# A change to a kernel

A Trainium2 kernel in raw Bass for eight cores. Each change is traced through the code before it is run; then its result is given, and at the end why.

## The inputs

From the reference program:

~~~python
D_MODEL = 1024
BATCH = 8
SEQ = 4096
DEPTH = 1
GLA_HEADS = 4
GLA_DK = 128
GLA_DV = 256
GLA_QK_W = GLA_HEADS * GLA_DK
GLA_V_W = GLA_HEADS * GLA_DV
GATE_RANK = 16
GATE_NORM = 16.0
CHUNK = 64
CONV_W = 1024
CONV_WIDTH = 3
MIX_W = GLA_V_W + CONV_W
SPLITS = [GLA_QK_W, GLA_QK_W, GLA_V_W, GLA_V_W, GATE_RANK, GATE_RANK,
          CONV_W, CONV_W, CONV_W, CONV_W]
IN_W = sum(SPLITS)
EPS = 1e-6
def setup_inputs(seed: int = 0) -> dict:
    key = jax.random.key(seed)
    ks = jax.random.split(key, 14)
    nrm = lambda k_, shp, sc: jax.random.normal(k_, shp, jnp.float32) * sc
    return {
        "x": nrm(ks[0], (BATCH, SEQ, D_MODEL), 1.0),
        "norm_g": 1.0 + nrm(ks[1], (DEPTH, D_MODEL), 0.02),
        "w_in": nrm(ks[2], (DEPTH, D_MODEL, IN_W), D_MODEL ** -0.5),
        "w_gk_f": nrm(ks[3], (DEPTH, GATE_RANK, GLA_QK_W), GATE_RANK ** -0.5),
        "b_gk_f": nrm(ks[4], (DEPTH, GLA_QK_W), 0.1),
        "w_gk_b": nrm(ks[5], (DEPTH, GATE_RANK, GLA_QK_W), GATE_RANK ** -0.5),
        "b_gk_b": nrm(ks[6], (DEPTH, GLA_QK_W), 0.1),
        "gla_norm_g": 1.0 + nrm(ks[7], (DEPTH, GLA_DV), 0.02),
        "conv_w": nrm(ks[8], (DEPTH, CONV_WIDTH, CONV_W), CONV_WIDTH ** -0.5),
        "conv_b": nrm(ks[9], (DEPTH, CONV_W), 0.02),
        "w_out": nrm(ks[10], (DEPTH, MIX_W, D_MODEL), MIX_W ** -0.5),
        "final_g": 1.0 + nrm(ks[11], (D_MODEL,), 0.02),
    }
~~~

## The kernel

This version passes the check below. Parts that the changes do not touch are left out, as marked.

~~~python
import numpy as np
from contextlib import ExitStack
import concourse.bass as bass
import concourse.mybir as mybir
from concourse.bass_utils import run_bass_kernel_spmd
F32 = mybir.dt.float32
BF16 = mybir.dt.bfloat16
I16 = mybir.dt.int16
AF = mybir.ActivationFunctionType
ALU = mybir.AluOpType
D = 1024
KC = 8
NH = 4
IN_W = 7200
EPS = 1e-6
OQ, OK_, OV, OZA, OLR, OB, OC, OH, OZC = 0, 512, 1024, 2048, 3072, 3104, 4128, 5152, 6176
QSCALE = 128.0 ** -0.5
CONV_OFF = (OH, OC, OZC, OB)
CONV_BANK = (2, 3, 0, 1)
def build(S=4096):
    NT = S // 128
    NG = S // 512
    UNITS = KC * NG
    U_END = (NG, 3 * NG, 5 * NG, 8 * NG)
    nc = bass.Bass("TRN2", target_bir_lowering=False, dynamic_dma_scratch_size=8192)
    x_d = nc.dram_tensor("x", [S, D], F32, kind="ExternalInput").ap()
    norm_g_d = nc.dram_tensor("norm_g", [D], F32, kind="ExternalInput").ap()
    w_in_d = nc.dram_tensor("w_in", [D, IN_W], F32, kind="ExternalInput").ap()
    w_gk_f_d = nc.dram_tensor("w_gk_f", [16, 512], F32, kind="ExternalInput").ap()
    b_gk_f_d = nc.dram_tensor("b_gk_f", [512], F32, kind="ExternalInput").ap()
    w_gk_b_d = nc.dram_tensor("w_gk_b", [16, 512], F32, kind="ExternalInput").ap()
    b_gk_b_d = nc.dram_tensor("b_gk_b", [512], F32, kind="ExternalInput").ap()
    gng_d = nc.dram_tensor("gla_norm_g", [256], F32, kind="ExternalInput").ap()
    conv_w_d = nc.dram_tensor("conv_w", [3, D], F32, kind="ExternalInput").ap()
    conv_b_d = nc.dram_tensor("conv_b", [D], F32, kind="ExternalInput").ap()
    w_out_d = nc.dram_tensor("w_out", [2048, D], F32, kind="ExternalInput").ap()
    final_g_d = nc.dram_tensor("final_g", [D], F32, kind="ExternalInput").ap()
    out_d = nc.dram_tensor("out", [S, D], F32, kind="ExternalOutput").ap()
    yT_d = nc.dram_tensor("yT_scratch", [16, 128, S], BF16, kind="Internal").ap()
    t2_d = nc.dram_tensor("t2_scratch", [NH, NG, 128, 1024], F32, kind="Internal").ap()
# ... lines 41 to 44 left out
    fills = [0] * 8
    def number(bank, key):
        fills[bank] += 1
        fill_no[key] = (bank, fills[bank])
    def first_part(h, n):
        lo, hi = 4 * U_END[h], 4 * U_END[h + 1]
        if n < 0:
            return lo
        return min(hi, lo + 2 + n * (hi - lo - 2) // (NT - 1))
    for t in range(NT):
        number(4 + t % 2, ("x", t))
    for g in range(NG):
        number(6, ("lr", g))
        for part in range(4):
            number(CONV_BANK[part], ("conv", 4 * g + part))
    for h in range(NH):
        for j in range(NG + 1):
            if j == 0 and h:
                number(6, ("Y", h * 16 - 1))
            if j < NG:
                r = h * NG + j
                number(0, ("gkf", r))
                number(1, ("gkb", r))
                number(2, ("q", r))
                number(3, ("k", r))
                number(4, ("vz_hi", r))
                number(6, ("vz_lo", r))
            if j:
                r = h * NG + j - 1
                number(0, ("T", r))
                number(1, ("A0", r))
                if j == NG and h < NH - 1:
                    for p in range(first_part(h, -1), first_part(h, 0)):
                        number(CONV_BANK[p % 4], ("conv", p))
                number(0, ("S_hi", r))
                number(1, ("A1", r))
                number(0, ("S_lo", r))
        for n in range(NT):
            if n < NT - 1:
                number(7, ("S", h * NT + n))
            if h < NH - 1:
                for p in range(first_part(h, n), first_part(h, n + 1)):
                    number(CONV_BANK[p % 4], ("conv", p))
            number(4 + n % 2, ("O", h * NT + n))
            if n % 2 and n >= 3:
                number(6, ("Y", h * 16 + (n - 3) // 2))
    number(6, ("Y", NH * 16 - 1))
    for t in range(NT):
        for half in range(2):
            number(2 * (t % 2) + half, ("out", 2 * t + half))
    with ExitStack() as st:
        def sb(name, shape, dt, stack=st, side=None):
            return stack.enter_context(nc.sbuf_tensor(name, shape, dt, side=side))
        def sem(name):
            return st.enter_context(nc.semaphore(name))
        ps = st.enter_context(nc.psum_tensor("ps", [128, 8, 512], F32))
        psh = ps.bitcast(BF16)
        ident = sb("ident", [128, 128], BF16, side="right")
        pmask = sb("pmask", [128, 2, 128], BF16, side="right")
        rm = sb("rm", [128, 512], F32, side="right")
        gcol = sb("gcol", [128, KC], F32, side="right")
        gngc = sb("gngc", [128, 2], F32, side="right")
# ... lines 107 to 114 left out
        Dall = sb("Dall", [128, 2, NT], F32, side="right")
        junk_o = sb("junk_o", [128, 256], BF16, side="right")
        T = [sb("T%d" % i, [128, 256], F32, side="right") for i in range(2)]
        with ExitStack() as p1:
            gexp = sb("gexp", [128, KC, 128], F32, p1, "right")
            junk_x = sb("junk_x", [128, D], BF16, p1, "right")
            xt = [sb("xt%d" % i, [128, D], F32, p1, "right") for i in range(6)]
            xn = [sb("xn%d" % i, [128, D], BF16, p1, "right") for i in range(4)]
        v = sb("v", [128, NT, 256], BF16, side="right")
        sbs = sb("sbs", [128, NT, 256], BF16, side="right")
        qf = sb("qf", [128, S], BF16, side="right")
        qb = sb("qb", [128, S], BF16, side="right")
        ktokf = sb("ktokf", [128, NT, 128], BF16, side="right")
        attm = sb("attm", [128, NT, 128], BF16, side="right")
        with ExitStack() as p4:
            yt = [None, None]
            yt[1] = sb("yt1", [128, 16, 512], BF16, p4)
            yt[0] = sb("yt0", [128, 16, 512], BF16, p4)
            wo = sb("wo", [128, 16, D], BF16, p4)
            r4 = [sb("r4_%d" % i, [128, D], F32, p4) for i in range(3)]
            fg = sb("fg", [128, D], F32, p4)
            x4 = [sb("x4_%d" % i, [128, D], F32, p4) for i in range(3)]
        hT = sb("hT", [128, NG, KC, 512], BF16)
        wc = [sb("wc%d" % i, [128, KC, 4, 128], BF16) for i in range(2)]
        wq = sb("wq", [128, KC, 128], BF16)
        wk = sb("wk", [128, KC, 128], BF16)
        wvz = sb("wvz", [128, KC, 512], BF16)
        with ExitStack() as p5:
            junk_r = sb("junk_r", [128, D], BF16, p5)
        u = [sb("u%d" % i, [128, 514], F32) for i in range(3)]
        ystg = [sb("ystg%d" % i, [128, 2, 512], BF16) for i in range(2)]
        t2r = [sb("t2r%d" % i, [128, 4, 256], F32) for i in range(2)]
        kf = sb("kf", [128, 512], BF16)
        kb = sb("kb", [128, 512], BF16)
        ktokb = sb("ktokb", [128, 4, 128], BF16)
        with ExitStack() as pr:
            sp = sb("sp", [128, 2, 512], F32, pr)
            cum = sb("cum", [128, 2, 512], F32, pr)
            E = sb("E", [128, 2, 512], F32, pr)
            Ei = sb("Ei", [128, 2, 512], F32, pr)
            sg = [sb("sg%d" % i, [128, 2, 256], F32, pr) for i in range(2)]
        with ExitStack() as pf:
            hcs = [sb("hcs%d" % i, [128, 512], F32, pf) for i in range(2)]
            sgz = [sb("sgz%d" % i, [128, 512], F32, pf) for i in range(3)]
            t1 = [sb("t1_%d" % i, [128, 512], F32, pf) for i in range(2)]
            yc = [sb("yc%d" % i, [128, 512], BF16, pf) for i in range(2)]
            sf = [sb("sf%d" % i, [128, 256], BF16, pf) for i in range(4)]
            ytok = [sb("ytok%d" % i, [128, 256], BF16, pf) for i in range(4)]
        with ExitStack() as py:
            y3 = sb("y3", [128, 2, S], BF16, py)
        wst = [r4[0], r4[1], r4[2], fg]
        def wo_at(c):
            return (4, 0, 12, 8)[c // 4] + c % 4
        full_s = [sem("bank%d_filled" % b) for b in range(8)]
        free_s = [sem("bank%d_evacuated" % b) for b in range(8)]
        s_cst, s_ld, s_wg, s_wlr = sem("const_set"), sem("const_loaded"), sem("wg_loaded"), sem("wlr_loaded")
        s_nb, s_gexp = sem("nbias_done"), sem("gexp_done")
        s_x = [sem("x_loaded%d" % i) for i in range(6)]
        s_ss, s_ln, s_rstd, s_xn = sem("sumsq_done"), sem("ln_done"), sem("rstd_done"), sem("xn_done")
        s_wc = [[sem("wc%d_%d_loaded" % (i, j)) for j in range(4)] for i in range(2)]
        s_wq, s_wk, s_wvz = sem("wq_loaded"), sem("wk_loaded"), sem("wvz_loaded")
        s_sgz, s_halo = sem("sgz_steps"), sem("halo_done")
        s_ta, s_tb, s_tc, s_yc = sem("tap1_done"), sem("tap0_done"), sem("tap2_done"), sem("yc_done")
        s_ycst = [sem("yc_stored%d" % i) for i in range(2)]
        s_sp, s_cum, s_E, s_Ei, s_D = sem("sp_done"), sem("cum_done"), sem("E_done"), sem("Ei_done"), sem("Dall_done")
        s_v, s_sg, s_att = sem("v_done"), sem("sg_steps"), sem("att_f_copied")
        s_To, s_sbs, s_sf = sem("odd_bwd_state_done"), sem("sbs_done"), sem("sf_done")
# ... lines 182 to 191 left out
        def full(key):
            bank, no = fill_no[key]
            return full_s[bank], no
        def free(key):
            bank, no = fill_no[key]
            return free_s[bank], no
        def halos_of(i):
            c, g = divmod(i, NG)
            return 16 * c + (2 * g + 3 if g < NG - 1 else 16)
        def stat_cols(i):
            o = 4 * (i % 16)
            return stat[:, o:o + 1], stat[:, o + 1:o + 2], stat[:, o + 2:o + 3]
        def tile_cols(t):
            o = 4 * (t % 4)
            return stat_t[:, o:o + 1], stat_t[:, o + 1:o + 2], stat_t[:, o + 2:o + 3]
        def odd_states(h, n):
            return h * (NT // 2 - 1) + (NT - 1 - n) // 2 + 1
        def group_of(r):
            return NG - 1 - r % NG
        with nc.Block() as block:
            @block.tensor
            def _(e):
                def before(key):
                    bank, no = fill_no[key]
                    if no > 1:
                        e.wait_ge(free_s[bank], no - 1)
                    return bank
                def conv_part(p):
                    i, part = divmod(p, 4)
                    c, g = divmod(i, NG)
                    b = before(("conv", p))
                    if g == 0:
                        e.wait_ge(s_wc[c % 2][part], 16 * (c // 2 + 1))
                    if c == 0 and part == 0:
                        e.wait_ge(*free(("x", 4 * g + 2)))
                        e.wait_ge(*free(("x", 4 * g + 3)))
                    for k in range(KC):
                        ins = e.matmul(ps[:, b, :], lhsT=wc[c % 2][:, k, part, :], rhs=hT[:, g, k, :],
                                       start=(k == 0), stop=(k == KC - 1))
                    ins.then_inc(full_s[b], 1)
# ... lines 232 to 241 left out
                for t in range(NT):
# ... lines 243 to 247 left out
                    if t >= 4:
                        if t % 4 == 0:
                            lowrank(t // 4 - 1)
                        conv_part(t - 4)
                lowrank(NG - 1)
                for p in range(4 * NG - 4, 4 * NG):
                    conv_part(p)
                for h in range(NH):
                    hc = slice(h * 128, (h + 1) * 128)
                    def gates(r):
                        tok = slice(group_of(r) * 512, (group_of(r) + 1) * 512)
                        if r == 0:
                            e.wait_ge(s_wg, 32)
                            e.wait_ge(*free(("lr", NG - 1)))
                        b = before(("gkf", r))
                        e.matmul(ps[:, b, :], lhsT=wg[:, 0, hc], rhs=lrT[:, tok], start=True, stop=True).then_inc(full_s[b], 1)
                        b = before(("gkb", r))
                        e.matmul(ps[:, b, :], lhsT=wg[:, 1, hc], rhs=lrT[:, tok], start=True, stop=True).then_inc(full_s[b], 1)
                    def q_proj(r):
                        b = before(("q", r))
                        if r % NG == 0:
                            e.wait_ge(s_wq, 16 * (h + 1))
                        for k in range(KC):
                            ins = e.matmul(ps[:, b, :], lhsT=wq[:, k, :], rhs=hT[:, group_of(r), k, :], start=(k == 0), stop=(k == KC - 1))
                        ins.then_inc(full_s[b], 1)
                    def k_proj(r):
                        b = before(("k", r))
                        if r % NG == 0:
                            e.wait_ge(s_wk, 16 * (h + 1))
                        for k in range(KC):
                            ins = e.matmul(ps[:, b, :], lhsT=wk[:, k, :], rhs=hT[:, group_of(r), k, :], start=(k == 0), stop=(k == KC - 1))
                        ins.then_inc(full_s[b], 1)
# ... lines 280 to 312 left out
                    def bwd_products(which, r):
                        b = before((which, r))
                        n0 = 4 * group_of(r) + (3 if which == "S_hi" else 1)
                        e.wait_ge(*free(("T", r)))
                        e.wait_ge(s_v, 2 * r + (1 if which == "S_hi" else 2))
                        for j in range(2):
                            n = n0 - j
                            if n:
                                ins = e.matmul(ps[:, b, j * 256:(j + 1) * 256], lhsT=ktokb[:, n % 4, :], rhs=v[:, n, :],
                                               start=True, stop=True)
                        ins.then_inc(full_s[b], 1)
                    def y_transposes(m):
                        b = before(("Y", m))
                        for j2 in range(2):
                            e.wait_ge(*free(("O", 2 * m + j2)))
                        for j2 in range(2):
                            for j in range(2):
                                ins = e.transpose(psh[:, b, j * 256 + j2 * 128:j * 256 + (j2 + 1) * 128],
                                                  ytok[(2 * m + j2) % 4][:, j * 128:(j + 1) * 128], ident[:])
                        ins.then_inc(full_s[b], 1)
                    r0 = h * NG
                    gates(r0)
                    q_proj(r0)
                    k_proj(r0)
                    if h:
                        y_transposes(16 * h - 1)
                    vz_proj("vz_hi", r0)
                    vz_proj("vz_lo", r0)
                    for r in range(r0 + 1, r0 + NG):
                        gates(r)
                        vz_proj("vz_hi", r)
                        key_transposes(r - 1)
                        scores("A0", r - 1)
                        q_proj(r)
                        bwd_products("S_hi", r - 1)
                        scores("A1", r - 1)
                        k_proj(r)
                        bwd_products("S_lo", r - 1)
                        vz_proj("vz_lo", r)
                    r = r0 + NG - 1
                    key_transposes(r)
                    scores("A0", r)
                    if h < NH - 1:
                        conv_part(4 * U_END[h])
                    bwd_products("S_hi", r)
                    scores("A1", r)
                    if h < NH - 1:
                        conv_part(4 * U_END[h] + 1)
                    bwd_products("S_lo", r)
                    def fwd_product(n):
# ... lines 363 to 366 left out
                    def chunk_out(n):
                        i = h * NT + n
                        ch = slice(n * 128, (n + 1) * 128)
                        b = before(("O", i))
                        if n == 0:
                            e.wait_ge(*free(("vz_hi", h * NG + NG - 1)))
                            e.wait_ge(*free(("A1", h * NG + NG - 1)))
                            e.wait_ge(s_sbs, (NT - 1) * (h + 1))
                        e.matmul(ps[:, b, 0:256], lhsT=attm[:, n, :], rhs=v[:, n, :], start=True, stop=False)
                        if n:
                            if n < NT - 1:
                                e.matmul(ps[:, b, 0:256], lhsT=qb[:, ch], rhs=sbs[:, n, :], start=False, stop=False)
                            e.wait_ge(s_sf, h * (NT - 1) + n)
                            e.matmul(ps[:, b, 0:256], lhsT=qf[:, ch], rhs=sf[n % 4][:], start=False, stop=True).then_inc(full_s[b], 1)
                        else:
                            e.matmul(ps[:, b, 0:256], lhsT=qb[:, ch], rhs=sbs[:, n, :], start=False, stop=True).then_inc(full_s[b], 1)
                    def slot(n):
                        if n < NT - 1:
                            fwd_product(n)
                        if h < NH - 1:
                            for p in range(first_part(h, n), first_part(h, n + 1)):
                                conv_part(p)
                        chunk_out(n)
                        if n % 2 and n >= 3:
                            y_transposes(16 * h + (n - 3) // 2)
                    if h < NH - 1:
                        for n in range(NT):
                            slot(n)
                def out_mm(t, half, cs):
                    g, tt = t // 4, t % 4
                    key = ("out", 2 * t + half)
                    if cs[0] == 8:
                        before(key)
                    if cs[0] == 8 and tt == 0 and half == 0:
                        e.wait_ge(s_yt[g % 2], 64 * (g // 2 + 1))
                    b = fill_no[key][0]
                    for c in cs:
                        if t == 0 and half == 0 and c in (8, 12):
                            e.wait_ge(s_wol[(c - 8) // 4], 16)
                        if t == 0 and half == 0 and c == 0:
                            e.wait_ge(s_wos, 8)
                        if c in (6, 7):
# ... lines 409 to 415 left out
                EARLY = list(range(8, 16)) + list(range(6))
                LATE = [6, 7]
                def out_late(t, half):
                    e.wait_ge(*free(("Y", 16 * (NH - 1) + t // 2)))
                    out_mm(t, half, LATE)
# ... lines 421 to 431 left out
                for t in range(2, NT):
                    for half in range(2):
# ... lines 434 to 437 left out
                        elif n == NT:
                            y_transposes(16 * NH - 1)
                        n += 1
            @block.scalar
            def _(e):
                def rms_rstd(i, src, n_elems, junk_ap):
# ... lines 444 to 448 left out
                    e.activation(out=rstd, in_=lnv, func=AF.Exp, scale=-0.5).then_inc(s_rstd, 1)
                def conv_part(p):
                    i, part = divmod(p, 4)
                    if part == 0:
                        e.wait_ge(*full(("conv", p)))
                        if i >= 2:
                            e.wait_ge(*free(("conv", 4 * (i - 2) + 1)))
                        e.activation(out=hcs[i % 2][:], in_=ps[:, CONV_BANK[0], :], func=AF.Copy).then_inc(free_s[CONV_BANK[0]], 1)
                    elif part == 2:
                        s = sgz[i % 3]
                        e.wait_ge(*full(("conv", p)))
                        if i >= 3:
                            e.wait_ge(s_yc, i - 2)
                        e.activation(out=s[:], in_=ps[:, CONV_BANK[2], :], func=AF.Exp, scale=-1.0).then_inc(s_sgz, 1)
                        e.wait_ge(s_sgz, 3 * i + 1)
                        e.activation(out=s[:], in_=s[:], func=AF.Ln, bias=1.0, scale=1.0).then_inc(s_sgz, 1)
                        e.wait_ge(s_sgz, 3 * i + 2)
                        e.activation(out=s[:], in_=s[:], func=AF.Exp, scale=-1.0).then_inc(s_sgz, 1)
                for t in range(NT):
                    e.wait_ge(s_x[t % 6], 16 * (t // 6 + 1))
                    rms_rstd(t, xt[t % 6][:], D, junk_x[:])
                    if t >= 6:
                        conv_part(t - 6)
                    if t >= 6 and t % 4 == 2:
                        g = t // 4 - 1
                        e.wait_ge(*full(("lr", g)))
                        e.activation(out=lrT[:, g * 512:(g + 1) * 512], in_=ps[0:32, 6, :], func=AF.Copy).then_inc(free_s[6], 1)
                for p in range(NT - 6, NT - 4):
                    conv_part(p)
                e.wait_ge(*full(("lr", NG - 1)))
                e.activation(out=lrT[:, S - 512:S], in_=ps[0:32, 6, :], func=AF.Copy).then_inc(free_s[6], 1)
                for p in range(NT - 4, NT):
                    conv_part(p)
                e.wait_ge(s_nb, 1)
                def gate_sp(r):
                    h = r // NG
                    e.wait_ge(*full(("gkf", r)))
                    if r % NG == 0:
                        e.wait_ge(*free(("conv", 4 * (U_END[h] - 1) + 1)))
                    if r:
                        e.wait_ge(s_cum, 2 * r)
                    e.activation(out=sp[:, 0, :], in_=ps[:, 0, :], func=AF.Exp, bias=nbias[:, h:h + 1], scale=-1.0).then_inc(free_s[0], 1)
                    e.wait_ge(*full(("gkb", r)))
                    e.activation(out=sp[:, 1, :], in_=ps[:, 1, :], func=AF.Exp, bias=nbias[:, 4 + h:5 + h], scale=-1.0).then_inc(free_s[1], 1)
                    e.wait_ge(*free(("gkf", r)))
                    e.wait_ge(*free(("gkb", r)))
                    e.activation(out=sp[:], in_=sp[:], func=AF.Ln, bias=1.0, scale=1.0).then_inc(s_sp, 1)
                def decays(r):
                    h = r // NG
                    e.wait_ge(s_cum, 2 * (r + 1))
                    if r:
                        e.wait_ge(*free(("q", r - 1)))
                        e.wait_ge(s_D, 2 * r)
                    e.activation(out=E[:], in_=cum[:], func=AF.Exp, scale=-1.0 / 16).then_inc(s_E, 1)
                    if r:
                        e.wait_ge(*free(("k", r - 1)))
                    if r % NG == 0:
                        for i in range(2):
                            e.wait_ge(s_ycst[i], 8 * U_END[h])
                    e.activation(out=Ei[:], in_=cum[:], func=AF.Exp, scale=1.0 / 16).then_inc(s_Ei, 1)
                def vz_evac(which, r):
                    b, g = (4 if which == "vz_hi" else 6), group_of(r)
                    t0 = 4 * g + (2 if which == "vz_hi" else 0)
                    i = 2 * r + (0 if which == "vz_hi" else 1)
                    s = sg[i % 2]
                    e.wait_ge(*full((which, r)))
                    e.activation(out=v[:, t0:t0 + 2, :], in_=ps[:, b:b + 2, 0:256], func=AF.Copy).then_inc(s_v, 1)
                    e.activation(out=s[:], in_=ps[:, b:b + 2, 256:512], func=AF.Exp, scale=-1.0).then_inc(s_sg, 1)
                    e.wait_ge(s_sg, 3 * i + 1)
                    e.activation(out=s[:], in_=s[:], func=AF.Ln, bias=1.0, scale=1.0).then_inc(s_sg, 1)
                    e.wait_ge(s_sg, 3 * i + 2)
                    e.activation(out=s[:], in_=s[:], func=AF.Exp, scale=-1.0).then_inc(s_sg, 1)
                def score_copy(which, r):
                    n = 4 * group_of(r) + (2 if which == "A1" else 0)
                    e.wait_ge(*full((which, r)))
                    e.activation(out=attm[:, n:n + 2, :], in_=ps[:, 1, 0:256].rearrange("p (j t) -> p j t", j=2), func=AF.Copy).then_inc(s_att, 1)
                def out_rstd(i):
                    e.wait_ge(*full(("O", i)))
                    rms_rstd(NT + i, ps[:, 4 + i % 2, 0:256], 256, junk_o[:])
                for h in range(NH):
                    r0 = h * NG
                    if h:
                        out_rstd(h * NT - 1)
                    gate_sp(r0)
                    decays(r0)
                    vz_evac("vz_hi", r0)
                    for r in range(r0 + 1, r0 + NG):
                        gate_sp(r)
                        vz_evac("vz_lo", r - 1)
# ... lines 538 to 540 left out
                        score_copy("A1", r - 1)
                    r = r0 + NG - 1
                    vz_evac("vz_lo", r)
                    score_copy("A0", r)
                    if h < NH - 1:
                        conv_part(4 * U_END[h])
                    score_copy("A1", r)
                    if h < NH - 1:
                        e.wait_ge(*free(("k", r)))
                        e.wait_ge(s_D, 2 * (r + 1))
                        for n in range(NT):
                            if n:
                                out_rstd(h * NT + n - 1)
                            for p in range(first_part(h, n), first_part(h, n + 1)):
                                conv_part(p)
                def tile_rstd(t):
                    for half in range(2):
# ... lines 558 to 578 left out
            def _(e):
                def conv_part(p):
                    i, part = divmod(p, 4)
                    b = CONV_BANK[part]
                    s = sgz[i % 3]
                    if part:
                        e.wait_ge(*full(("conv", p)))
                    if part == 1:
                        e.wait_ge(*free(("conv", p - 1)))
                        e.tensor_tensor(out=u[i % 3][:, 1:513], in0=ps[:, b, :], in1=hcs[i % 2][:], op=ALU.mult).then_inc(free_s[b], 1)
                    elif part == 2:
                        e.wait_ge(s_sgz, 3 * i + 3)
                        e.tensor_tensor(out=s[:], in0=ps[:, b, :], in1=s[:], op=ALU.mult).then_inc(free_s[b], 1)
                    elif part == 3:
                        e.wait_ge(*free(("conv", p - 1)))
                        e.tensor_tensor(out=s[:], in0=ps[:, b, :], in1=s[:], op=ALU.mult).then_inc(free_s[b], 1)
                        if i % NG:
                            conv_taps(i - 1)
                        if i % NG == NG - 1:
                            conv_taps(i)
                def conv_taps(i):
# ... lines 600 to 606 left out
                    e.scalar_tensor_tensor(out=t[:], in0=w[:, 2:514], scalar=cw[:, 2, c:c + 1], in1=t[:],
                                           op0=ALU.mult, op1=ALU.add).then_inc(s_tc, 1)
                e.wait_ge(s_ld, 96)
                e.tensor_scalar(out=nbias[:], in0=nbias[:], scalar1=-1.0, scalar2=None, op0=ALU.mult).then_inc(s_nb, 1)
                e.wait_ge(s_cst, 4)
                for c in range(KC):
                    e.tensor_scalar(out=gexp[:, c, :], in0=gexp[:, c, :], scalar1=gcol[:, c:c + 1], scalar2=None,
                                    op0=ALU.mult).then_inc(s_gexp, 1)
                e.wait_ge(s_gexp, KC)
                for t in range(NT):
                    e.wait_ge(*full(("x", t)))
                    e.tensor_tensor(out=hT[:, t // 4, :, (t % 4) * 128:(t % 4 + 1) * 128],
                                    in0=psh[:, 4 + t % 2, :].rearrange("p (c t) -> p c t", c=KC),
                                    in1=gexp[:], op=ALU.mult).then_inc(free_s[4 + t % 2], 1)
                    if t >= 5:
                        conv_part(t - 5)
                for p in range(NT - 5, NT):
                    conv_part(p)
                def scans(r):
                    e.wait_ge(s_sp, r + 1)
                    if r % NG == 0:
                        e.wait_ge(s_yc, U_END[r // NG])
                    if r:
                        e.wait_ge(s_Ei, r)
                    e.tensor_tensor_scan(out=cum[:, 0, :], data0=rm[:], data1=sp[:, 0, :], initial=0.0,
                                         op0=ALU.mult, op1=ALU.add).then_inc(s_cum, 1)
                    e.tensor_tensor_scan(out=cum[:, 1, ::-1], data0=rm[:], data1=sp[:, 1, ::-1], initial=0.0,
                                         op0=ALU.mult, op1=ALU.add).then_inc(s_cum, 1)
                def q_decays(r):
                    tok = slice(group_of(r) * 512, (group_of(r) + 1) * 512)
                    e.wait_ge(*full(("q", r)))
                    e.wait_ge(s_E, r + 1)
                    e.scalar_tensor_tensor(out=qf[:, tok], in0=ps[:, 2, :], scalar=QSCALE, in1=E[:, 0, :], op0=ALU.mult, op1=ALU.mult)
                    e.scalar_tensor_tensor(out=qb[:, tok], in0=ps[:, 2, :], scalar=QSCALE, in1=E[:, 1, :],
                                           op0=ALU.mult, op1=ALU.mult).then_inc(free_s[2], 1)
                def k_decays(r):
                    e.wait_ge(*full(("k", r)))
                    e.wait_ge(s_Ei, r + 1)
                    e.tensor_tensor(out=kf[:], in0=ps[:, 3, :], in1=Ei[:, 0, :], op=ALU.mult)
                    e.tensor_tensor(out=kb[:], in0=ps[:, 3, :], in1=Ei[:, 1, :], op=ALU.mult).then_inc(free_s[3], 1)
                def key_copies(r):
                    g = group_of(r)
                    e.wait_ge(*full(("T", r)))
                    e.tensor_copy(out=ktokb[:], in_=psh[:, 0, 0:512].rearrange("p (j d) -> p j d", j=4))
                    e.tensor_copy(out=ktokf[:, 4 * g:4 * g + 4, :],
                                  in_=psh[:, 0, 512:1024].rearrange("p (j d) -> p j d", j=4)).then_inc(free_s[0], 1)
                def score_merge(which, r):
                    n = 4 * group_of(r) + (2 if which == "A1" else 0)
                    e.wait_ge(s_att, 2 * r + (2 if which == "A1" else 1))
                    e.copy_predicated(out=attm[:, n:n + 2, :], mask=pmask[:].bitcast(I16),
                                      data=ps[:, 1, 256:512].rearrange("p (j t) -> p j t", j=2)).then_inc(free_s[1], 1)
                def z_gate(which, r):
                    g = group_of(r)
                    b, j = (4, 2) if which == "vz_hi" else (6, 0)
                    i = 2 * r + (0 if which == "vz_hi" else 1)
                    e.wait_ge(s_sg, 3 * i + 3)
                    if which == "vz_hi" and g < NG - 2:
                        e.wait_ge(s_t2st[g % 2], 16 * (3 * (r // NG) + (NG - 1 - g) // 2))
                    e.tensor_tensor(out=t2r[g % 2][:, j:j + 2, :], in0=ps[:, b:b + 2, 256:512], in1=sg[i % 2][:], op=ALU.mult).then_inc(free_s[b], 1)
                def bwd_states(which, r):
                    h, g = r // NG, group_of(r)
                    n0 = 4 * g + (3 if which == "S_hi" else 1)
                    e.wait_ge(*full((which, r)))
                    for j in range(2):
                        n = n0 - j
                        if n == 0:
                            continue
                        done = h * (NT - 1) + (NT - 1 - n)
                        src = ps[:, 0, j * 256:(j + 1) * 256]
                        last = (s_To, free_s[0])[j if n > 1 else 1]
                        if n == NT - 1:
                            if h:
                                e.wait_ge(s_sf, h * (NT - 1))
                            e.tensor_copy(out=T[n % 2][:], in_=src).then_inc(last, 1)
                            continue
                        if n <= NT - 3:
                            e.wait_ge(s_sbs, done - 1)
                        if j:
                            e.wait_ge(s_To, odd_states(h, n + 1))
                        else:
                            e.wait_ge(*free(("S_hi", r) if which == "S_lo" else ("S_lo", r - 1)))
                            e.wait_ge(s_D, 2 * (r + 1))
                        e.scalar_tensor_tensor(out=T[n % 2][:], in0=T[(n + 1) % 2][:], scalar=Dall[:, 1, n + 1:n + 2],
                                               in1=src, op0=ALU.mult, op1=ALU.add).then_inc(last, 1)
                def y_evac(m):
                    h, m1 = divmod(m, 16)
                    g = m1 // 2
                    i = h * NG + g
                    e.wait_ge(*full(("Y", m)))
                    src = psh[:, 6, 0:512].rearrange("p (j t) -> p j t", j=2)
                    if h == NH - 1:
                        e.tensor_copy(out=y3[:, :, m1 * 256:(m1 + 1) * 256], in_=src).then_inc(free_s[6], 1)
                    else:
                        if m1 % 2 == 0 and i >= 2:
                            e.wait_ge(s_yst[i % 2], 16 * (i // 2))
                        e.tensor_copy(out=ystg[i % 2][:, :, (m1 % 2) * 256:(m1 % 2 + 1) * 256], in_=src).then_inc(free_s[6], 1)
                def fwd_state(h, n):
                    i = h * NT + n
                    e.wait_ge(*full(("S", i)))
                    if n == 0:
                        e.wait_ge(s_sbs, (NT - 1) * (h + 1))
                        e.tensor_copy(out=T[0][:], in_=ps[:, 7, 0:256]).then_inc(free_s[7], 1)
                        return
                    if n >= 2:
                        e.wait_ge(s_sf, h * (NT - 1) + n - 1)
                    e.wait_ge(*free(("S", i - 1)))
                    e.scalar_tensor_tensor(out=T[n % 2][:], in0=T[(n + 1) % 2][:], scalar=Dall[:, 0, n - 1:n],
                                           in1=ps[:, 7, 0:256], op0=ALU.mult, op1=ALU.add).then_inc(free_s[7], 1)
                def y_gate(i):
                    h, n = divmod(i, NT)
                    g = n // 4
                    e.wait_ge(s_rstd, NT + i + 1)
                    if n % 4 == 0 and g >= 2:
                        e.wait_ge(s_t2ld[g % 2], 16 * (3 * h + g // 2))
                    if i >= 4:
                        e.wait_ge(*full(("Y", (i - 4) // 2)))
                    e.scalar_tensor_tensor(out=ytok[i % 4][:], in0=ps[:, 4 + i % 2, 0:256], scalar=stat_cols(NT + i)[2],
                                           in1=t2r[g % 2][:, n % 4, :], op0=ALU.mult, op1=ALU.mult).then_inc(free_s[4 + i % 2], 1)
                e.wait_ge(s_cst, 9)
                for h in range(NH):
                    r0 = h * NG
                    if h:
                        y_evac(16 * h - 2)
                        y_gate(h * NT - 1)
                    scans(r0)
                    if h:
                        y_evac(16 * h - 1)
                    q_decays(r0)
                    k_decays(r0)
                    z_gate("vz_hi", r0)
                    for r in range(r0 + 1, r0 + NG):
                        scans(r)
                        key_copies(r - 1)
                        score_merge("A0", r - 1)
                        z_gate("vz_lo", r - 1)
                        q_decays(r)
                        bwd_states("S_hi", r - 1)
                        k_decays(r)
                        bwd_states("S_lo", r - 1)
                        z_gate("vz_hi", r)
                        score_merge("A1", r - 1)
                    r = r0 + NG - 1
                    key_copies(r)
                    score_merge("A0", r)
                    z_gate("vz_lo", r)
                    bwd_states("S_hi", r)
                    score_merge("A1", r)
                    if h < NH - 1:
                        conv_part(4 * U_END[h] + 1)
                    bwd_states("S_lo", r)
                    if h < NH - 1:
                        for n in range(NT):
                            if n < NT - 1:
                                fwd_state(h, n)
                            p0, p1 = first_part(h, n), first_part(h, n + 1)
                            for p in range(p0, p1):
                                conv_part(p)
                                if p == p0 and n:
                                    y_gate(h * NT + n - 1)
                            if p0 == p1 and n:
                                y_gate(h * NT + n - 1)
                            if n % 2 == 0 and n >= 4:
                                y_evac(16 * h + (n - 4) // 2)
                def slot(n):
                    if n < NT - 1:
                        fwd_state(NH - 1, n)
                    if n:
                        y_gate((NH - 1) * NT + n - 1)
                    if n % 2 == 0 and n >= 4:
                        y_evac(16 * (NH - 1) + (n - 4) // 2)
                def resid(t, half):
                    hs = slice(half * 512, (half + 1) * 512)
                    if half == 0:
                        e.wait_ge(s_x4[t % 3], 16 * (t // 3 + 1))
                        if t >= 3:
                            e.wait_ge(s_out[t % 3], 16 * (t // 3))
                    e.wait_ge(*full(("out", 2 * t + half)))
                    b = 2 * (t % 2) + half
                    e.tensor_tensor(out=r4[t % 3][:, hs], in0=ps[:, b, :], in1=x4[t % 3][:, hs], op=ALU.add).then_inc(free_s[b], 1)
                def final(t):
                    e.wait_ge(s_trstd, t + 1)
# ... lines 788 to 815 left out
            def _(e):
# ... lines 817 to 846 left out
                e.dma_start(out=wg[16:32, 1, :], in_=w_gk_b_d).then_inc(s_wg, 16)
                def conv_part(p):
                    i, part = divmod(p, 4)
                    c, g = divmod(i, NG)
                    if part == 1:
                        e.wait_ge(*free(("conv", p)))
                        w = u[i % 3]
                        if g:
                            prev = u[(i - 1) % 3]
                            e.tensor_copy(out=w[:, 0:1], in_=prev[:, 512:513]).then_inc(s_halo, 1)
                            e.tensor_copy(out=prev[:, 513:514], in_=w[:, 1:2]).then_inc(s_halo, 1)
                        else:
                            e.memset(w[:, 0:1], 0.0).then_inc(s_halo, 1)
                        if g == NG - 1:
                            e.memset(w[:, 513:514], 0.0).then_inc(s_halo, 1)
                        if i >= 2:
                            e.wait_ge(s_yc, i - 1)
                        e.tensor_scalar(out=t1[i % 2][:], in0=w[:, 1:513], scalar1=cw[:, 1, c:c + 1], scalar2=cb[:, c:c + 1],
                                        op0=ALU.mult, op1=ALU.add).then_inc(s_ta, 1)
                    elif part == 3:
                        if g:
                            conv_end(i - 1)
                        if g == NG - 1:
                            conv_end(i)
                def conv_end(i):
                    e.wait_ge(s_tc, i + 1)
                    if i >= 2:
                        e.wait_ge(s_ycst[i % 2], 16 * (i // 2))
                    e.tensor_tensor(out=yc[i % 2][:], in0=t1[i % 2][:], in1=sgz[i % 3][:], op=ALU.mult).then_inc(s_yc, 1)
                e.wait_ge(s_ld, 96)
                for t in range(NT):
# ... lines 878 to 886 left out
                    if t >= 6:
                        conv_part(t - 6)
                for p in range(NT - 6, NT):
                    conv_part(p)
                def decay_ends(r):
                    g = group_of(r)
                    e.wait_ge(s_E, r + 1)
                    e.tensor_copy(out=Dall[:, 0, 4 * g:4 * g + 4], in_=E[:, 0, 127:512:128]).then_inc(s_D, 1)
                    e.tensor_copy(out=Dall[:, 1, 4 * g:4 * g + 4], in_=E[:, 1, 0:512:128]).then_inc(s_D, 1)
                def bwd_casts(which, r):
                    g = group_of(r)
                    n0 = 4 * g + (3 if which == "S_hi" else 1)
                    e.wait_ge(s_D, 2 * (r + 1))
                    for n in (n0, n0 - 1):
                        if n == 0:
                            continue
                        if n % 2 and n > 1:
                            e.wait_ge(s_To, odd_states(r // NG, n))
                        else:
# ... lines 906 to 915 left out
                def load_wo(j):
                    e.wait_ge(*full(("vz_lo", (NH - 1) * NG + j)))
                    c = 8 + 4 * j
                    e.dma_start(out=wo[:, wo_at(c):wo_at(c) + 4, :], in_=w_out_v[:, c:c + 4, :]).then_inc(s_wol[j], 16)
# ... lines 920 to 925 left out
                for h in range(NH):
                    r0 = h * NG
                    decay_ends(r0)
                    for r in range(r0 + 1, r0 + NG):
                        j = r - r0
                        decay_ends(r)
                        if h == NH - 1:
                            if j in (1, 2):
                                load_wo(j - 1)
                            if j in (3, 4):
                                scale_wo(j - 3)
                        bwd_casts("S_hi", r - 1)
                        bwd_casts("S_lo", r - 1)
                    r = r0 + NG - 1
                    bwd_casts("S_hi", r)
                    if h < NH - 1:
                        conv_part(4 * U_END[h] + 1)
                    bwd_casts("S_lo", r)
                    if h < NH - 1:
                        load_qkvz(h + 1)
                        for n in range(NT):
                            if n < NT - 1:
                                fwd_cast(h, n)
                            for p in range(first_part(h, n), first_part(h, n + 1)):
                                conv_part(p)
                                c = p // (4 * NG)
                                if p % (4 * NG) == 6 and c + 1 < KC:
                                    load_wc(c + 1)
                def store_out(t):
                    e.wait_ge(s_fin, t + 1)
                    e.dma_start(out=out_d[t * 128:(t + 1) * 128, :], in_=r4[t % 3][:]).then_inc(s_out[t % 3], 16)
# ... lines 957 to 971 left out
            def _(e):
                def load_x(t):
                    if t >= 6:
                        e.wait_ge(s_xn, t - 5)
                    e.dma_start(out=xt[t % 6][:], in_=x_d[t * 128:(t + 1) * 128, :]).then_inc(s_x[t % 6], 16)
# ... lines 977 to 984 left out
                def store_yc(i):
                    c, g = divmod(i, NG)
                    e.wait_ge(s_yc, i + 1)
                    e.dma_start(out=yT_v[:, 8 + c, g * 512:(g + 1) * 512], in_=yc[i % 2][:]).then_inc(s_ycst[i % 2], 16)
                def store_after(p):
                    i, part = divmod(p, 4)
                    if part == 3 and i % NG:
                        store_yc(i - 1)
                    if part == 3 and i % NG == NG - 1:
                        store_yc(i)
                for t in range(3, NT):
# ... lines 996 to 1000 left out
                def store_t2(r):
                    h, g = r // NG, group_of(r)
                    e.wait_ge(*free(("vz_hi", r)))
                    e.wait_ge(*free(("vz_lo", r)))
                    e.dma_start(out=t2_d[h, g], in_=t2r[g % 2][:].rearrange("p t v -> p (t v)")).then_inc(s_t2st[g % 2], 16)
                def load_t2(h, g):
                    for j2 in range(2):
                        e.wait_ge(*free(("O", h * NT + 4 * (g - 2) + 2 + j2)))
                    e.wait_ge(s_t2st[g % 2], 48 * (h + 1))
                    e.dma_start(out=t2r[g % 2][:].rearrange("p t v -> p (t v)"), in_=t2_d[h, g]).then_inc(s_t2ld[g % 2], 16)
                def store_y(m):
                    h, g = m // 16, m % 16 // 2
                    i = h * NG + g
                    e.wait_ge(*free(("Y", m)))
                    e.dma_start(out=yT_v[:, 2 * h:2 * h + 2, g * 512:(g + 1) * 512], in_=ystg[i % 2][:]).then_inc(s_yst[i % 2], 16)
# ... lines 1016 to 1022 left out
                def load_yt(g):
                    if g == 0:
                        for i in range(2):
                            e.wait_ge(s_ycst[i], 8 * UNITS)
                            e.wait_ge(s_yst[i], 8 * (NH - 1) * NG)
                    if g < 2:
# ... lines 1029 to 1034 left out
                def load_x4(t):
                    if t >= 3:
                        for half in range(2):
                            e.wait_ge(*free(("out", 2 * (t - 3) + half)))
                    e.dma_start(out=x4[t % 3][:], in_=x_d[t * 128:(t + 1) * 128, :]).then_inc(s_x4[t % 3], 16)
                for h in range(NH):
                    r0 = h * NG
                    if h:
                        store_y(16 * h - 1)
                    if h == NH - 1:
                        stage_w_out(0)
                    for r in range(r0, r0 + NG - 2):
                        store_t2(r)
                        if h == NH - 1 and r == r0 + 3:
                            stage_w_out(1)
                    if h < NH - 1:
                        for n in range(NT):
                            if n % 4 == 0 and 4 <= n < NT - 4:
                                load_t2(h, n // 4 + 1)
                            for p in range(first_part(h, n - 1), first_part(h, n)):
                                store_after(p)
                            if n % 4 == 2 and n >= 6:
                                store_y(16 * h + (n - 4) // 2)
                        for p in range(first_part(h, NT - 1), first_part(h, NT)):
                            store_after(p)
                load_yt(0)
# ... lines 1061 to 1069 left out
                for t in range(2, NT):
                    for half in range(2):
                        if n % 4 == 0 and n < NT - 4:
                            load_t2(NH - 1, n // 4 + 1)
                        n += 1
                    if t + 1 < NT:
                        load_x4(t + 1)
                    if t % 4 == 0 and t // 4 + 1 < NG and t >= 4:
                        load_yt(t // 4 + 1)
    return nc
_NC_CACHE = {}
def kernel(x, norm_g, w_in, w_gk_f, b_gk_f, w_gk_b, b_gk_b, gla_norm_g, conv_w, conv_b, w_out, final_g):
    x = np.asarray(x, dtype=np.float32)
    B, S, _ = x.shape
    if S not in _NC_CACHE:
# ... lines 1085 to 1100 left out
~~~

## The check

Each version is built for the chip and then run in the instruction-level simulator with its race detector on. The run must end, and the outputs must be finite and agree with the reference within bounds. A version can fail by a data race, a semaphore race, a deadlock, NaN or inf, wrong values, a read of memory that it has not written, or a refusal by the build. The simulator fills memory that was never written with NaN and refuses most reads of bytes that still belong to an earlier tile.

## Change 1, to the kernel above

~~~diff
--- before.py
+++ after.py
@@ -60,6 +60,7 @@
     for h in range(NH):
         for j in range(NG + 1):
             if j == 0 and h:
+                number(6, ("Y", h * 16 - 2))
                 number(6, ("Y", h * 16 - 1))
             if j < NG:
                 r = h * NG + j
@@ -86,7 +87,7 @@
                 for p in range(first_part(h, n), first_part(h, n + 1)):
                     number(CONV_BANK[p % 4], ("conv", p))
             number(4 + n % 2, ("O", h * NT + n))
-            if n % 2 and n >= 3:
+            if n % 2 and n >= 3 and (n < NT - 1 or h == NH - 1):
                 number(6, ("Y", h * 16 + (n - 3) // 2))
     number(6, ("Y", NH * 16 - 1))
     for t in range(NT):
@@ -141,7 +142,6 @@
         wvz = sb("wvz", [128, KC, 512], BF16)
         with ExitStack() as p5:
             junk_r = sb("junk_r", [128, D], BF16, p5)
-        u = [sb("u%d" % i, [128, 514], F32) for i in range(3)]
         ystg = [sb("ystg%d" % i, [128, 2, 512], BF16) for i in range(2)]
         t2r = [sb("t2r%d" % i, [128, 4, 256], F32) for i in range(2)]
         kf = sb("kf", [128, 512], BF16)
@@ -155,6 +155,7 @@
             sg = [sb("sg%d" % i, [128, 2, 256], F32, pr) for i in range(2)]
         with ExitStack() as pf:
             hcs = [sb("hcs%d" % i, [128, 512], F32, pf) for i in range(2)]
+            u = [sb("u%d" % i, [128, 514], F32, pf) for i in range(3)]
             sgz = [sb("sgz%d" % i, [128, 512], F32, pf) for i in range(3)]
             t1 = [sb("t1_%d" % i, [128, 512], F32, pf) for i in range(2)]
             yc = [sb("yc%d" % i, [128, 512], BF16, pf) for i in range(2)]
@@ -331,8 +332,10 @@
                                                   ytok[(2 * m + j2) % 4][:, j * 128:(j + 1) * 128], ident[:])
                         ins.then_inc(full_s[b], 1)
                     r0 = h * NG
+                    q_proj(r0)
                     gates(r0)
-                    q_proj(r0)
+                    if h:
+                        y_transposes(16 * h - 2)
                     k_proj(r0)
                     if h:
                         y_transposes(16 * h - 1)
@@ -387,7 +390,7 @@
                             for p in range(first_part(h, n), first_part(h, n + 1)):
                                 conv_part(p)
                         chunk_out(n)
-                        if n % 2 and n >= 3:
+                        if n % 2 and n >= 3 and (n < NT - 1 or h == NH - 1):
                             y_transposes(16 * h + (n - 3) // 2)
                     if h < NH - 1:
                         for n in range(NT):
@@ -499,12 +502,11 @@
                     if r:
                         e.wait_ge(*free(("q", r - 1)))
                         e.wait_ge(s_D, 2 * r)
+                    if r % NG == 0:
+                        e.wait_ge(s_yc, U_END[h])
                     e.activation(out=E[:], in_=cum[:], func=AF.Exp, scale=-1.0 / 16).then_inc(s_E, 1)
                     if r:
                         e.wait_ge(*free(("k", r - 1)))
-                    if r % NG == 0:
-                        for i in range(2):
-                            e.wait_ge(s_ycst[i], 8 * U_END[h])
                     e.activation(out=Ei[:], in_=cum[:], func=AF.Exp, scale=1.0 / 16).then_inc(s_Ei, 1)
                 def vz_evac(which, r):
                     b, g = (4 if which == "vz_hi" else 6), group_of(r)
@@ -625,7 +627,7 @@
                 def scans(r):
                     e.wait_ge(s_sp, r + 1)
                     if r % NG == 0:
-                        e.wait_ge(s_yc, U_END[r // NG])
+                        e.wait_ge(s_tc, U_END[r // NG])
                     if r:
                         e.wait_ge(s_Ei, r)
                     e.tensor_tensor_scan(out=cum[:, 0, :], data0=rm[:], data1=sp[:, 0, :], initial=0.0,
@@ -726,8 +728,8 @@
                 for h in range(NH):
                     r0 = h * NG
                     if h:
+                        y_gate(h * NT - 1)
                         y_evac(16 * h - 2)
-                        y_gate(h * NT - 1)
                     scans(r0)
                     if h:
                         y_evac(16 * h - 1)
@@ -739,8 +741,8 @@
                         key_copies(r - 1)
                         score_merge("A0", r - 1)
                         z_gate("vz_lo", r - 1)
+                        bwd_states("S_hi", r - 1)
                         q_decays(r)
-                        bwd_states("S_hi", r - 1)
                         k_decays(r)
                         bwd_states("S_lo", r - 1)
                         z_gate("vz_hi", r)
@@ -758,15 +760,12 @@
                         for n in range(NT):
                             if n < NT - 1:
                                 fwd_state(h, n)
-                            p0, p1 = first_part(h, n), first_part(h, n + 1)
-                            for p in range(p0, p1):
-                                conv_part(p)
-                                if p == p0 and n:
-                                    y_gate(h * NT + n - 1)
-                            if p0 == p1 and n:
-                                y_gate(h * NT + n - 1)
                             if n % 2 == 0 and n >= 4:
                                 y_evac(16 * h + (n - 4) // 2)
+                            if n:
+                                y_gate(h * NT + n - 1)
+                            for p in range(first_part(h, n), first_part(h, n + 1)):
+                                conv_part(p)
                 def slot(n):
                     if n < NT - 1:
                         fwd_state(NH - 1, n)
~~~

### Trace

1. Hunks in order.
- Fill numbers: `("Y", h*16-2)` moves from slot NT-1 of heads 0..2 to j == 0 of the next head (bank 6).
- `u` (3 x 2056 B) leaves the permanent part and joins `pf`, between `hcs` and `sgz`.
- Tensor: `q_proj(r0)` goes before `gates(r0)`; `y_transposes(16h-2)` moves after the gates; slot 31 loses it.
- Scalar `decays`: the `s_ycst` wait before Ei is dropped; an `s_yc` wait before E is added.
- Vector `scans`: `s_yc` becomes `s_tc`.
- Vector head top: `y_gate(h*NT-1)` precedes `y_evac(16h-2)`.
- Vector r loop: `bwd_states("S_hi", r-1)` precedes `q_decays(r)`.
- Vector slots: order is now fwd_state, y_evac, y_gate, conv parts.

2. Do bank 6 numbers match issue order? With NT = 32, slot 31 gave (31-3)//2 = 14, so m = 16h'+14, which is 16h-2 for h = h'+1. The sequence was Y(16h-3), Y(16h-2), Y(16h-1), vz_lo(r0). It is unchanged, because no other bank 6 fill lies between. Tensor issues Y(16h-3) in slot 29, then the pair Y(16h-2), Y(16h-1), then vz_lo. Head 3 keeps slot 31 through `h == NH - 1`. Banks 0 to 3 each keep their own order when q (bank 2) passes gkf/gkb (0, 1). The numbers agree.

3. Layout, offsets from the common base of pr, pf and py. pr: sp 0-4096, cum 4096-8192, E 8192-12288, Ei 12288-16384, sg0 16384-18432, sg1 18432-20480. New pf, by sizes alone: hcs 0-4096, u0 4096-6152, u1 6152-8208, u2 8208-10264, sgz0 -12312, sgz1 -14360, sgz2 -16408, t1_0 -18456, t1_1 -20504, yc -22552, sf -24600, ytok -26648. The old pf ended at 20480 with 6168 B of u outside; 20480 + 6168 = 26648, so the peak is equal. y3 takes 0-16384.

4. Does another overlay shift? p4 holds 16384*2 + 32768 + 12288 + 4096 + 12288 = 94208 B. hT, wc, wq, wk and wvz hold 65536 + 16384 + 2048 + 2048 + 8192 = 94208 B. So junk_r (2048 B) lay on u0 and now lies exactly on `ystg[0]`. The last ystg0 store is i = 22 in head 2. `load_yt(0)` waits `s_yst[i], 8*(NH-1)*NG` = 192, which is 12 stores of 16 per buffer. Output matmuls wait on `s_yt`, and the final statistics need `r4` built from those fills. tile_rstd is partly left out, but its input comes through that chain, so the junk write follows the stores.

5. May scans overwrite u with cum while something still reads it? cum covers u0 and most of u1. Readers are the gpsimd halo copies and tap 1, and Vector's taps. U_END = 8, 24, 40 for heads 0, 1, 2 and 64 for head 3, always a unit with g = 7, so both taps 6 and 7 run in part 3. The last tap adds `s_tc`; it accumulates on the t1 made by gpsimd's `s_ta` operation, which follows that unit's halo writes in gpsimd order. The opening lines of conv_taps are left out. `s_tc >= U_END[h]` therefore says u is finished. conv_end reads only t1 and sgz, neither of which overlaps cum, so weakening `s_yc` here loses nothing.

6. E, Ei and sg at r0: E covers the end of u1, u2 and sgz0. Ei covers sgz0's last bytes, sgz1 and sgz2. sg covers sgz2's last bytes and t1. The last reader of sgz and t1 is conv_end, which adds `s_yc`; `e.wait_ge(s_yc, U_END[h])` now stands before E. Ei and vz_evac follow it on Scalar. yc starts beyond sg1's end at 20480, so the dropped store wait guarded nothing that remains overlaid.

7. Opposite direction: the first conv unit of a head against late pr readers. For i = 8, Vector part 1 writes u2, which is E. Scalar's reads of cum end before `s_Ei`, awaited in k_decays(r). gpsimd's decay_ends reads E and adds s_D. Vector's `bwd_states("S_hi", r)` just before the part, at n = 3 with j = 0, runs `e.wait_ge(s_D, 2 * (r + 1))`. That closes u2; i = 24 (u0) and i = 40 (u1) meet the same waits.

8. t1 for i = 8 lies on sg0 and the first bytes of sg1. gpsimd waits `free(("conv", p))`, added by a Vector instruction after `z_gate("vz_lo", r)`. The Trainium skill describes VectorE's queue as strict FIFO, so both z gates precede that count. For sgz2 on sg0's last region, does Scalar's `free(("k", r))` cover z_gate vz_hi, which comes after k_decays? It does not by itself. But conv part 2 fills bank 0 after S_lo(r), so Tensor waits for Vector's S_lo release, which follows the z gates, and Scalar waits on that fill. The order holds through Tensor.

9. y3 in head 3 overlays cum, E, Ei and finished conv buffers. The first y_evac comes after all decays; gpsimd's E reads are covered by s_D in bwd_states. sf and ytok, now outside pr and y3, lose overlaps.

10. Can the new head top deadlock? Take h = 1. Vector slot 31 does y_gate(30), then comes y_gate(31). That needs O 31, whose bank 5 was freed by y_gate(29) in slot 30, and Scalar's out_rstd(31), first on its new head. Next y_evac(14) needs Tensor's Y14 behind q_proj and the gates. q needs wq, loaded by a call ahead of gpsimd's slots (load_qkvz left out), and bank 2 from Scalar; the gates need banks 0 and 1 from Vector's finished conv parts. Y14 needs O 28 and 29, freed by slot 30, and Y13's evacuation, also slot 30. Y15 needs y_gate(31) and y_evac(14), both ahead of scans. No cycle appears.

11. ytok reuse: y_gate(31) writes ytok[3] after `full(("Y", 13))`; Y14 reads ytok[0] and [1]. y_gate(32) waits for Y14. No slot is overwritten early.

12. S_hi before q_decays: does S_hi(r-1) need anything from decays(r)? Take iteration r0+2: n = 27 waits three casts and n = 26 waits four, i.e. states 31..28, done by gpsimd in iteration r0+1. Its s_D value is 2r, from decay_ends(r-1). Tensor's S_hi(r-1) follows q_proj(r), which waits only q(r-1). Scalar's 538-540 are left out, but neither operand nor count of S_hi needs E(r). This closes.

13. Slots: at n = 4, y_evac(0) needs Y0 from Tensor slot 3, whose O 0 and 1 are freed by slot 2. At n = 12, m1 = 4 wants the store of unit i-2; for head 0 that is store_y(1) at Sync n = 6, behind load_t2 at n = 4, which needs y_gate(3) in Vector slot 4. n = 30 takes Y13 from slot 29. y_gate(n-1) needs out_rstd(n-1), placed before Scalar's conv parts of slot n, so conv is not behind itself.

14. Head boundary stores: y_evac(14) waits `s_yst[1]` >= 48 with i = 7, met by units 1, 3 and 5 (the last at n = 26). Sync's store_y(15) follows y_evac(15).

15. Forecast: no fault was found. The riskiest access is u sharing bytes with cum and E; `s_tc` in scans, `s_yc` in decays and `s_D` in bwd_states close it. Residual doubt rests on the omitted opening of conv_taps and on tile_rstd. The version is expected to pass.

Verdict before the run: it passes the check (chance of passing: 88 in 100).

### Result

The version failed with a data race.

~~~text
RaceCondition: Single-core race (core 0)
READ(Dall) without proper synchronization with prior op WRITE(Dall) which is Pool instruction #94, but this READ is only synchronized with Pool instructions through #92.
Prior Instruction I-14720 :  PL TensorCopy out=[dt.float32@Dall_set+60:[[64, 128], [1, 4]]] in=[dt.float32@E_set+512:[[1024, 128], [128, 4]]]  update:S[Dall_done]++1
Current Instruction I-11231 : DVE TensorScalarPtr out=[dt.float32@T0_set:[[256, 128], [1, 256]]] in=[dt.float32@T1_set:[[256, 128], [1, 256]], dt.float32@Dall_set+63:[[64, 128], [1, 1]], dt.float32@ps_set+256:[[4096, 128], [1, 256]]] op0=AluOpType.mult reverse0=False op1=AluOpType.add reverse1=False apply_transpose=False is_tensor_scalar_addr=False is_scalar_tensor_tensor=True is_tensor_tensor_scan=False negate_second_output=False  update:S[bank0_evacuated]++1
~~~

## Trying a fix

The Vector read is `Dall_set+63`, `Dall[:, 1, 31]`; out T0, in T1 and `ps_set+256` make it n = 30, j = 1 of `bwd_states("S_hi", ...)`, a head's first group. The unordered write, Pool #94, is the second copy of `decay_ends` for g = 7. In that call n = 31 is copied and continues, and n = 30 waits only on `s_To`, Vector's own count, so neither reaches the `s_D` wait in the else branch. Formerly `q_decays(r)` came first: its `s_E` wait followed Scalar's `e.wait_ge(s_D, 2 * r)` in `decays`. Putting S_hi(r-1) ahead of it removed that cover. Step 12 checked only iteration r0+2. The repair must order Pool's count before n = 30. Hoisting the wait to both j branches does so and keeps the new order; every other group already has it at j = 0.

~~~diff
--- before.py
+++ after.py
@@ -688,5 +688,5 @@
                         else:
                             e.wait_ge(*free(("S_hi", r) if which == "S_lo" else ("S_lo", r - 1)))
-                            e.wait_ge(s_D, 2 * (r + 1))
+                        e.wait_ge(s_D, 2 * (r + 1))
                         e.scalar_tensor_tensor(out=T[n % 2][:], in0=T[(n + 1) % 2][:], scalar=Dall[:, 1, n + 1:n + 2],
                                                in1=src, op0=ALU.mult, op1=ALU.add).then_inc(last, 1)
~~~

For the first group, called with its own r, the wait for 2 * (r + 1) counts both of that group's Pool copies. They need only E(r), which Vector's earlier `q_decays` already awaited, so no cycle arises. Other calls repeat a count already met at j = 0. No fill number or byte moves. The remaining risk is a second race hidden behind this one, in the u overlay or the reordered head tops; the printed waits appear to cover both. Chance of passing: 86 in 100.

The patched version passed the check.

The run confirms that ordering n = 30 after Pool's count clears the race, and that no second fault shows in the simulator; the patched version was not run on a chip. The patch cures the fault and keeps S_hi ahead of `q_decays`; elsewhere the j = 1 wait repeats one already met. "waits only on `s_To`" is too narrow: `e.wait_ge(*full((which, r)))`, Tensor's count, also precedes n = 30 but does not cover these Pool writes.

## Why change 1 failed

The rule is in the Trainium skill's architecture page: engines synchronize only through semaphores, and unsynced access to the same memory is a real hazard. A chip could therefore read a stale or unset decay (not run). Before the change these lines were protected indirectly, through Scalar: the `s_E` wait in `q_decays` came first on Vector and carried the `s_D` count with it. No wait printed inside `bwd_states` did that for the `S_hi` call of a head's first group.

The trace in hindsight. Step 12 went wrong. It asked about the moved `bwd_states("S_hi", r-1)` but tried only iteration r0+2, where n = 27 enters the branch holding the `s_D` wait and n = 26 comes after that wait on the same engine. The first trip, r = r0+1, was not traced. The claim "neither operand nor count of S_hi needs E(r)" is literally right but misses what the `s_E` wait of the passed call carried. The printed `continue`, `if n <= NT - 3` and `if j:` were enough to show the gap.

Step 15 carried the error on by reporting no fault and expecting a pass. The uses of `s_D` in steps 7, 9 and 15 concern E and the buffers laid over it; they stand, since there n = 3 with j = 0 does reach the wait, and the patched version leaves that wait in force. Step 8 also misplaces a region: by the trace's own offsets sgz2 reaches sg0's first 24 bytes, not its last, which leaves its ordering argument intact. The recounted sizes and bank numbers agree.

To carry over. When a call moves ahead of another on one engine, list the waits of the call it passed and the orders they carry through other engines, then run the moved call's first trip, where `continue` and boundary tests may skip its own waits.
